# A change to a kernel

A Trainium2 kernel in raw Bass. Each change is traced through the code before it is run; then its result is given, and at the end why.

## The inputs

From the reference program:

~~~python
D_MODEL = 1024
BATCH = 1
SEQ = 512
DEPTH = 1
MEM_LEN = 256
HEAD_DIM = 64
NSA_HEADS = 16
NSA_KV_GROUPS = 4
NSA_HPG = NSA_HEADS // NSA_KV_GROUPS
CMP_LEN = 32
CMP_STRIDE = 16
CMP_HIDDEN = 256
SEL_BLOCK = 64
SEL_TOPK = 8
WINDOW = 512
Q_BLOCK = 128
ROPE_THETA = 500000.0
ROPE_DIM = HEAD_DIM // 4
RNN_WIDTH = D_MODEL
RNN_BLOCKS = 16
RNN_BLOCK_DIM = RNN_WIDTH // RNN_BLOCKS
CONV_WIDTH = 4
RGLRU_C = 8.0
XATTN_HEADS = 4
XATTN_WIDTH = XATTN_HEADS * HEAD_DIM
D_FF = 4 * D_MODEL
N_BRANCHES = 3
RMS_EPS = 1e-6
NSA_Q = NSA_HEADS * HEAD_DIM
NSA_KV = NSA_KV_GROUPS * HEAD_DIM
NSA_GATES = NSA_HEADS * 3
IN_WIDTHS = (NSA_Q, NSA_KV, NSA_KV, NSA_KV, NSA_KV, NSA_KV, NSA_KV, NSA_GATES,
             RNN_WIDTH, RNN_WIDTH, XATTN_WIDTH, N_BRANCHES * D_MODEL)
D_IN = sum(IN_WIDTHS)
DEPTH_2 = 2
SSM_WIDTH = 512
SSM_GROUP = 16
SSM_GROUPS = SSM_WIDTH // SSM_GROUP
SSM_STATE = 64
LOG_DT_MIN = math.log(1e-3)
LOG_DT_MAX = math.log(1e-1)
ATTN_HEADS = 8
D_FF_2 = 2816
def setup_inputs(seed=0):
    out = dict(first_inputs(seed))
    for name, value in second_inputs(seed + 1).items():
        if name != "x":
            out[name + "_2"] = value
    return out
def setup_inputs(seed=0):
    import zlib
    import numpy as np
    out = dict(_drawn_inputs(seed))
    spreads = {}
    factors = {'g_mix': 7.248,
     'cmp_pos_k': 8.0,
     'cmp_pos_v': 28.111,
     'b_rg_a': 8.0,
     'b_rg_i': 8.0,
     'g_mem': 8.0,
     'g_mlp': 2.957,
     'g_final': 2.69,
     'mod_b_2': 2.959,
     'norm_pre_2': 4.381,
     'norm_post_2': 5.799,
     'ssm_a_re_2': 64.0,
     'ssm_a_im_2': 12.371,
     'ssm_log_dt_2': 17.417,
     'ssm_b_re_2': 22.168,
     'ssm_b_im_2': 27.854,
     'ssm_c_re_2': 24.095,
     'ssm_c_im_2': 24.708}
    for name, (base, spread) in spreads.items():
        noise = np.random.default_rng([zlib.crc32(name.encode()), seed]).standard_normal(out[name].shape)
        drawn = base * np.exp(spread * noise) if base else spread * noise
        out[name] = __import__('jax').numpy.asarray(drawn.astype(out[name].dtype))
    for name, factor in factors.items():
        out[name] = (out[name] * factor).astype(out[name].dtype)
    return out
~~~

## The kernel

This version passes the check below. Parts that the changes do not touch are left out, as marked.

~~~python
import itertools
import math
from contextlib import ExitStack
import numpy as np
import concourse.bass as bass
from concourse import mybir
F32 = mybir.dt.float32
F32R = mybir.dt.float32r
BF16 = mybir.dt.bfloat16
ALU = mybir.AluOpType
ACT = mybir.ActivationFunctionType
AX = mybir.AxisListType
# ... lines 13 to 20 left out
def _cols(table, items):
    at = 0
    for name, n in items:
        table[name] = (at, n)
# ... lines 25 to 31 stand in the diff
                 ("fb", 16), ("are", 64), ("aim", 64), ("ldt", 64), ("pos_k", 16), ("pos_v", 16)])
class Done:
    def __init__(self, tag, sem, marks):
        self.tag, self.sem, self.n, self.marks = tag, sem, 0, marks
    def up(self, *names):
        self.n += 1
        for x in names:
            self.marks[x] = (self.tag, self.n)
        return self.sem, 1
    def note(self, *names):
        for x in names:
            self.marks[x] = (self.tag, self.n)
# ... lines 44 to 46 left out
    def __init__(self, name, srcs, kts, w, tok=False, n=512, nt=4, raw=False, ring=True, wide=False):
        self.name, self.srcs, self.kts, self.w, self.tok, self.n, self.raw = name, srcs, kts, w, tok, n, raw
# ... lines 49 to 71 left out
def plan(A, ssm_in, ssm_out):
    S = []
# ... lines 74 to 112 left out
    before = None
# ... lines 114 to 117 left out
        st.split = []
# ... lines 119 to 125 left out
        st.first = not st.raw and (before is None or before.raw)
        before = st
# ... lines 128 to 132 left out
def program(nc, A, out, marks_in):
    marks = {}
    ctx = ExitStack()
    with ctx:
        def sb(name, shape, dt=F32):
            return ctx.enter_context(nc.sbuf_tensor(name, shape, dt))
        def sem(name):
            return ctx.enter_context(nc.semaphore(name))
        TE, AC, DV, PO = [Done(x, sem(f"{x}_done"), marks) for x in ("pe", "act", "dve", "pool")]
        dones = {d.tag: d for d in (TE, AC, DV, PO)}
        def at(*name):
            if marks_in is None:
                return TE.sem, 1
            tag, n = marks_in[name]
            return dones[tag].sem, n
# ... lines 148 to 150 left out
        hT = sb("hT", [128, 8, 512])
        XH = sb("XH", [128, 8, 512], F32R)
        XL = sb("XL", [128, 8, 512], F32R)
        wslots = [sb(f"w{i}", [128, 2048]) for i in range(3)]
        whl = [(sb(f"wh{i}", [128, 2048], F32R), sb(f"wl{i}", [128, 2048], F32R)) for i in range(2)]
        with nc.sbuf_tensor("rows0", [128, 512], F32R) as rows0, nc.sbuf_tensor("rows1", [128, 512], F32R) as rows1, \
                nc.sbuf_tensor("pick", [128, 8, 128], F32R) as pick:
            pass
        mreg = sb("mreg", [128, 2304])
# ... lines 160 to 170 stand in the diff
        with nc.sbuf_tensor("HH", [128, 8, 512], F32R) as HH, nc.sbuf_tensor("HL", [128, 8, 512], F32R) as HL, \
                nc.sbuf_tensor("YT", [128, 8, 512], F32) as YT:
            pass
        with nc.sbuf_tensor("lower", [128, 4096], F32), nc.sbuf_tensor("GH", [128, 4, 512], F32R) as GH, \
                nc.sbuf_tensor("GL", [128, 4, 512], F32R) as GL:
# ... lines 176 to 178 left out
        banks = [pall[:, 512 * i:512 * i + 512] for i in range(8)]
# ... lines 180 to 188 left out
        st_of, stages = plan(A, ssm_in, ssm_out)
        def c(name, a=0, b=None, rows=128):
            o, n = CF[name]
            return cf[0:rows, o + a:o + (n if b is None else b)]
# ... lines 193 to 195 left out
        def p(name, i=0, n=1, rows=128):
            o, _ = PR[name]
            return pr[0:rows, o + i:o + i + n]
# ... lines 199 to 204 left out
        def last_mm(name):
            return at("mm", st_of[name].o[-1][-1])
        def newc(i, n=8):
            return cols[:, 64 + i:64 + i + n]
# ... lines 209 to 240 left out
        memT = big(6144, 8, 256)
# ... lines 242 to 249 left out
        Y = YT[:, :, :]
# ... lines 251 to 289 left out
        def barrier(own, eng, i):
            own.note(("bar", i, own.tag))
            eng.wait_ge(*own.now())
            for d in dones.values():
                if d is not own and (marks_in is None or marks_in[("bar", i, d.tag)][1] > 0):
                    eng.wait_ge(*at("bar", i, d.tag))
# ... lines 296 to 354 left out
        def _(pe):
# ... lines 356 to 374 left out
            def tokens(s, x, k, t):
                if s.name[0] == "u":
                    return x[:, k, t::4]
                return x[:, k, t * 128:t * 128 + 128]
            def wide_gemm(s, xh, xl, xw):
                tiles = s.o[0] + s.o[1]
                for t, half in ((0, 0), (1, 0), (0, 1), (1, 1), (2, 1), (3, 1), (2, 0), (3, 0)):
                    o = tiles[t]
                    if (t, half) in ((0, 0), (0, 1)):
                        pe.wait_ge(*at("lo", s.b[half]))
                    first = half == (0, 0, 1, 1)[t]
# ... lines 386 to 399 stand in the diff
                        yield False
                    else:
                        x.then_inc(*TE.up(("mm", o), *([("split_free", s.split[0]), ("split_free", s.split[0] + 2)]
# ... lines 403 to 407 left out
            def gemm(s, xh, xl=None, xw=None):
# ... lines 409 to 411 left out
                kts, w, n = s.kts, s.w, s.n
                for g, b in enumerate(s.b):
                    if s.raw:
                        pe.wait_ge(w_landed[b % 3], 16 * (b // 3 + 1))
                        hi = wslots[b % 3]
# ... lines 417 to 428 stand in the diff
                                if s.raw:
                                    x = mm(dst, xh[:, k, t * 128:t * 128 + 128], hi[:, cs], start=k == 0, stop=fin)
                                else:
                                    th, tl = tokens(s, xh, k, t), tokens(s, xl, k, t)
# ... lines 433 to 435 left out
                            else:
                                dst, cs = banks[o % 2][0:s.m, 0:n], slice(k * w + t * 128, k * w + t * 128 + s.m)
# ... lines 438 to 450 left out
            def run(s, xh, xl=None, xw=None, after=None):
                for whole in gemm(s, xh, xl, xw):
                    if whole:
# ... lines 454 to 469 stand in the diff
                    pe.wait_ge(*at("rope_out", r - 2))
# ... lines 471 to 503 left out
                values(n - 1, units[n - 1])
# ... lines 505 to 511 stand in the diff
            def rope_after(first):
                count = [first]
                def after():
                    if count[0] > first:
                        rot(count[0] - 1, 512, (count[0] - 1) % 2)
                    count[0] += 1
# ... lines 518 to 571 left out
                    x = nc.tensor.transpose(banks[b][0:64, i * 128:(i + 1) * 128], PcS[:, 64 * i:64 * i + 64], c("ident"))
# ... lines 573 to 663 left out
            count = [0]
            def after_r():
                if count[0]:
                    gates(count[0] - 1)
                count[0] += 1
            run(st_of["r"], XH, XL, None, after_r)
# ... lines 670 to 676 stand in the diff
                next(job)
            pe.wait_ge(*at("ev", st_of["mv"].o[-1][-1]))
            attend([cross_unit(n) for n in range(16)], job)
            barrier(TE, pe, "cross")
# ... lines 681 to 687 left out
                x.then_inc(*TE.up(("xo", j)))
# ... lines 689 to 729 stand in the diff
                spread(("y", r), 512)
                if r != (1, 2):
                    h_sums(r)
            def ffn(l, f):
                r = (l, 2 * f)
                i = 2 * l + f
                pre(r)
                extra = ssm_build(l) if f == 0 else iter(())
                def after():
                    next(extra, None)
                for q in range(3):
                    run(st_of[("in", i, q)], XH, XL, xw(r) if q == 0 else None, after)
                    run(st_of[("out", i, q)], HH, HL, hw(i, q), after)
                post(r)
# ... lines 744 to 804 left out
                    x = nc.tensor.transpose(banks[7][:, j * 64:(j + 1) * 64], ty[:, 7 - j, :], c("ident")[0:64, 0:64])
# ... lines 806 to 833 left out
            def key_scores(l, n):
                pr, kb = n // 4, n % 4
                q0 = 128 * kb
                pair = [banks[2 + 2 * (n % 3) + par] for par in range(2)]
# ... lines 838 to 849 left out
            def key_values(l, n):
# ... lines 851 to 853 left out
                if kb == 0 and pr >= 2:
                    pe.wait_ge(*at("gl", l, "a", pr - 2))
                pe.wait_ge(*at("weights", l, n, 1))
                for par in range(2):
                    h = 2 * pr + par
# ... lines 859 to 864 stand in the diff
                pre(r)
                jobs = {"u": gemm(st_of[("u", l)], XH, XL, xw(r)), "f": gemm(st_of[("f", l)], XH, XL),
                        "v": gemm(st_of[("mv", l)], XH, XL)}
# ... lines 868 to 878 left out
                tiles = itertools.count()
                def turn_f():
# ... lines 881 to 887 left out
                    if tile == 8:
                        pe.wait_ge(*at("log_f", l))
# ... lines 890 to 896 stand in the diff
                    x = nc.tensor.transpose(banks[4][:, 8 * t:8 * t + 8], tmps[6][0:8, t * 128:(t + 1) * 128],
                                            c("ident")[0:8, 0:8])
                x.then_inc(*TE.up(("cum_turn", l)))
                run(st_of[("mk", l)], XH, XL)
                for what, n in FOX_STEPS:
# ... lines 902 to 905 left out
                    elif what == "t":
                        if n < 16:
                            key_scores(l, n)
# ... lines 909 to 915 stand in the diff
                ffn(l, 1)
        @block.scalar
        def _(act):
# ... lines 919 to 925 left out
            def hi(s, g):
# ... lines 927 to 943 left out
            def run(s, fn):
                for _ in evict(s, fn):
                    pass
            def nothing(at_, o, bank):
                pass
            def squares(r, src, n, wait=None):
                for k in range(8):
                    if wait is not None:
                        wait(k)
                    if k >= 4:
                        act.wait_ge(*at("sq_mm", r, k - 4))
                    actf(tmps[k % 4][:, 0:n], src(k), ACT.Square).then_inc(*AC.up(("sq", r, k)))
# ... lines 956 to 964 stand in the diff
                actf(dst[:, k, :], x, ACT.Copy).then_inc(*AC.up(("xh", r, k)))
            squares("mix", lambda k: hT[:, k, :], 512)
# ... lines 967 to 973 stand in the diff
                    actf(dst(j), bank[:, 0:dst(j).shape[-1]], ACT.Copy).then_inc(*AC.up(("ev", o)))
                return fn
            run(st_of["v"], copy_to(lambda j: V[:, j, :]))
            def g_out(t, o, bank):
                act.wait_ge(*at("mm", o))
                actf(tmps[6][0:48, :], bank[0:48, :], ACT.Copy).then_inc(*AC.up(("ev", o), ("g_raw",)))
            run(st_of["g"], g_out)
            def rope_in(first, scale):
                def fn(j, o, bank):
                    r = first + j
                    act.wait_ge(*at("mm", o))
                    if r >= 2:
                        act.wait_ge(*at("rope_out", r - 2))
                    actf(tmps[2 * (r % 2)][:, :], bank[:, :], ACT.Copy, scale=scale).then_inc(
                        *AC.up(("ev", o), ("rope_in", r)))
# ... lines 989 to 1152 left out
            barrier(AC, act, "cross")
            for j in range(8):
                act.wait_ge(*at("xo", j))
                actf(yx[:, j, :], banks[3 + j % 2][:, :], ACT.Copy).then_inc(*AC.up(("yx", j)))
            for _ in job:
                pass
# ... lines 1159 to 1171 stand in the diff
            for q in range(4):
                def up_out(j, o, bank):
# ... lines 1174 to 1178 left out
                    actf(tmps[j % 3][:, :], bank[:, :], ACT.Relu).then_inc(*AC.up(("ev", o), ("relu", q, j)))
                    if j >= 1:
                        h_high(("mlp", q), j - 1, tmps[3 + (j - 1) % 3], at("squared", q, j - 1))
                    if j == 7:
                        h_high(("mlp", q), 7, tmps[3 + 7 % 3], at("squared", q, 7))
# ... lines 1184 to 1220 stand in the diff
                w = [tmps[5][:, 32 * i:32 * i + 32] for i in range(12)]
                dt, th, T_, s1, s2 = w[1], w[2], w[4], w[7], w[8]
# ... lines 1223 to 1278 left out
            def ffn(l, f, before):
                r = (l, 2 * f)
                i = 2 * l + f
                pre(r, before)
                extra = ssm_build(l) if f == 0 else iter(())
                for q in range(3):
                    def in_out(at_, o, bank):
                        j = 2 * (at_ // 4) + at_ % 2
                        if at_ % 4 < 2:
                            act.wait_ge(*at("mm", o))
                            if j >= 4:
                                act.wait_ge(*at("hl", i, q, j - 4))
                            actf(tmps[j % 4][:, :], bank[:, :], ACT.Silu).then_inc(*AC.up(("ev", o), ("silu", i, q, j)))
                        else:
                            h_high((i, q), j, tmps[j % 4], at("gu", i, q, j))
                        next(extra, None)
                    if q > 0:
                        act.wait_ge(*last_mm(("out", i, q - 1)))
                    run(st_of[("in", i, q)], in_out)
                    def y_out(j, o, bank):
                        if q == 0:
                            act.wait_ge(*at("mm", o))
                            actf(Y[:, j, :], bank[:, :], ACT.Copy).then_inc(*AC.up(("ev", o), ("y0", i, j)))
                        if q == 2:
                            y_square(r, j, at("y_new", i, j))
# ... lines 1304 to 1311 stand in the diff
                    act.wait_ge(*at("mm", o))
                    if at_ == 0:
                        act.wait_ge(*at("ssm_tables", l))
                    actf(ut[:, :, at_, :], bank[:, :].rearrange("p (g n) -> p g n", g=32), ACT.Copy).then_inc(*AC.up(("ev", o)))
                def f_out(j, o, bank):
                    act.wait_ge(*at("mm", o))
                    actf(tmps[6][0:8, :], bank[0:8, :], ACT.Copy).then_inc(*AC.up(("ev", o), ("f_in", l)))
# ... lines 1319 to 1365 left out
                    def fn(j, o, bank):
                        act.wait_ge(*at("mm", o))
                        actf(dst[:, j, :], bank[:, :], ACT.Copy, scale=scale).then_inc(*AC.up(("ev", o)))
# ... lines 1369 to 1430 left out
        def _(dve):
# ... lines 1432 to 1438 left out
            def own():
                dve.wait_ge(*DV.now())
# ... lines 1441 to 1489 left out
            def lo(s, g):
                b, i = s.b[g], s.split[g]
                dve.wait_ge(*at("hi", b))
                h, low = whl[i % 2]
# ... lines 1494 to 1508 left out
            def run(s, fn=None):
                for whole in evict(s, fn):
# ... lines 1511 to 1532 stand in the diff
                dve.wait_ge(*at("rot", r))
# ... lines 1534 to 1536 left out
            def k_out(r):
                rope(r, 512, r % 2, c("ropeS"))
                dst = (ksd, kwd)[r // 2]
# ... lines 1540 to 1710 left out
            run(st_of["r"], r_out)
# ... lines 1712 to 1720 stand in the diff
            def m_out(at_, o, bank):
# ... lines 1722 to 1751 left out
            barrier(DV, dve, "cross")
# ... lines 1753 to 1755 left out
            def add_h(j, o, bank):
# ... lines 1757 to 1777 stand in the diff
                own()
                ts(gc, mc[:, 8:16], 1.0, None, ALU.add).then_inc(*DV.up())
# ... lines 1780 to 1797 stand in the diff
                ts(gc, mc[:, 16:24], res, None, ALU.mult).then_inc(*DV.up())
# ... lines 1799 to 1819 stand in the diff
                w = [tmps[5][:, 32 * i:32 * i + 32] for i in range(12)]
                def pw(i):
                    return tmps[5][:, 384 + 32 * i:416 + 32 * i] if i < 4 else tmps[6][:, 32 * i - 128:32 * i - 96]
                ar, dt, th, q, T_, em, rr, s1, s2, c1, t, d2 = w
                nre, nim, ai = w[3], w[1], w[2]
                AI = p("aim", 32 * l, 32)
                sg, nsg = c("sgn"), c("nsgn")
                def slot():
# ... lines 1828 to 1833 stand in the diff
                slot()
                yield
                own()
                ts(q, th, 1.0 / (2 * math.pi), 12582912.0, ALU.mult, ALU.add).then_inc(*DV.up())
# ... lines 1838 to 2033 left out
            def ffn(l, f):
                r = (l, 2 * f)
                i = 2 * l + f
                pre(r)
                extra = ssm_build(l) if f == 0 else iter(())
                for q in range(3):
                    def in_out(at_, o, bank):
                        j = 2 * (at_ // 4) + at_ % 2
                        if at_ % 4 >= 2:
                            dve.wait_ge(*at("mm", o))
                            dve.wait_ge(*at("silu", i, q, j))
                            tt(tmps[j % 4][:, :], tmps[j % 4][:, :], bank[:, :], ALU.mult).then_inc(
                                *DV.up(("gu", i, q, j), ("ev", o)))
                        next(extra, None)
                    def y_out(j, o, bank):
                        if q > 0:
                            dve.wait_ge(*at("mm", o))
                            tt(Y[:, j, :], Y[:, j, :], bank[:, :], ALU.add).then_inc(
                                *DV.up(("ev", o), *([("y_new", i, j)] if q == 2 else [])))
                        next(extra, None)
                    run(st_of[("in", i, q)], in_out)
                    run(st_of[("out", i, q)], y_out)
                for _ in extra:
                    pass
                post(r, 0.5)
# ... lines 2059 to 2120 left out
                    v.tensor_tensor_scan(tmps[5][0:8, :], c("one", rows=8).to_broadcast([8, 512]), banks[3][0:8, :], 0.0,
                                         ALU.mult, ALU.add).then_inc(*DV.up())
# ... lines 2123 to 2171 left out
        def _(pool):
# ... lines 2173 to 2175 left out
            def own():
                pool.wait_ge(*PO.now())
            def low(r, k, x, *free):
                for f in free:
                    pool.wait_ge(*f)
                pool.wait_ge(*at("xh", r, k))
                tt(XL[:, k, :], x, XH[:, k, :].bitcast(F32), ALU.subtract).then_inc(*PO.up(("xl", r, k)))
            def rope_c(r, n, t, C):
                pool.wait_ge(*at("rope_in", r))
                if r != "kc" and r >= 2:
                    pool.wait_ge(*at("rope_out", r - 2))
# ... lines 2187 to 2194 stand in the diff
            rope_c("kc", 124, 0, c("cmpC"))
            barrier(PO, pool, "cmp")
            pool.wait_ge(*last_mm("gr"))
            for x in ncolT:
                gp.memset(x.bitcast(F32), 0.0).then_inc(*PO.up(("ncol_zero",)))
# ... lines 2200 to 2213 left out
            def m_out(at_):
# ... lines 2215 to 2220 left out
                elif b == 2:
                    pool.wait_ge(*at("gated", at_))
                    own()
                    tt(ym[:, j, :], yrnn[:, j, :], qT[:, j, :], ALU.add).then_inc(*PO.up())
                    own()
                    tt(ym[:, j, :], ym[:, j, :], yx[:, j, :], ALU.add).then_inc(*PO.up(("ym", j)))
            barrier(PO, pool, "cross")
            for at_ in range(8, 24):
# ... lines 2229 to 2237 stand in the diff
                pool.wait_ge(*at("hh", *name, j))
                tt(HL[:, j, :], t[:, :], HH[:, j, :].bitcast(F32), ALU.subtract).then_inc(*PO.up(("hl", *name, j)))
            for q in range(4):
                for j in range(8):
                    pool.wait_ge(*at("relu", q, j))
                    own()
                    tt(tmps[3 + j % 3][:, :], tmps[j % 3][:, :], tmps[j % 3][:, :], ALU.mult).then_inc(
                        *PO.up(("squared", q, j)))
# ... lines 2246 to 2258 stand in the diff
                    own()
                    tt(tmps[4][:, :], tmps[4][:, :], tmps[j % 2][:, :], ALU.add).then_inc(
                        *PO.up(("y_add", r, j), *([("y_acc", r)] if j == 6 else [])))
            def ffn(l, f):
                r = (l, 2 * f)
                i = 2 * l + f
                for q, nk in enumerate((8, 8, 6)):
# ... lines 2266 to 2272 stand in the diff
                pool.wait_ge(*last_mm(("out", 2 * l, 2)))
                pool.wait_ge(*at("post", (l, 0), "dve"))
                own()
                for i in range(2):
                    gp.memset(S8[i].rearrange("p (g c) -> p g c", g=8)[:, :, 0:1], 0.0).then_inc(*PO.up(("ssm_zero", l)))
# ... lines 2278 to 2297 left out
                for j in range(8):
# ... lines 2299 to 2303 left out
                    tt(mg[:, j, :], ya[:, j, :], yb[:, j, :], ALU.add).then_inc(*PO.up(("mg", l, j)))
# ... lines 2305 to 2311 stand in the diff
def _consts():
    cf = np.zeros((128, NCF), np.float32)
    def put(name, v):
# ... lines 2315 to 2321 stand in the diff
    put("sgn", np.where(np.arange(128) < 64, 1.0, -1.0)[:, None])
    put("nsgn", np.where(np.arange(128) < 64, -1.0, 1.0)[:, None])
    inv = (1.0 / (np.float32(500000.0) ** (np.arange(0, 16, 2, dtype=np.float32) / np.float32(16)))).astype(np.float32)
    def rope(pos):
        ang = (pos.astype(np.float32)[:, None] * inv[None, :]).astype(np.float32)
        C = np.ones((128, len(pos)), np.float32)
        S = np.zeros((128, len(pos)), np.float32)
# ... lines 2329 to 2333 left out
    C, S = rope(np.arange(512))
    put("ropeC", C)
    put("ropeS", S)
    C, S = rope(np.arange(NCMP) * 16 + 31)
    put("cmpC", np.tile(C, (1, 4)))
    put("cmpS", np.tile(S, (1, 4)))
# ... lines 2340 to 2371 left out
def _layout(I):
# ... lines 2373 to 2376 left out
    def put(name, v, i=0):
        o, _ = PR[name]
        pr[0:v.shape[0], o + i:o + i + v.shape[1]] = v
# ... lines 2380 to 2424 left out
    mk = f("w_mem_kv")[0]
# ... lines 2426 to 2437 left out
    S = lambda fn: np.stack([fn(l) for l in range(2)])
# ... lines 2439 to 2477 left out
~~~

## The check

Each version is built for the chip and then run in the instruction-level simulator with its race detector on. The run must end, and the outputs must be finite and agree with the reference within bounds. A version can fail by a data race, a semaphore race, a deadlock, NaN or inf, wrong values, a read of memory that it has not written, or a refusal by the build. The simulator fills memory that was never written with NaN and refuses most reads of bytes that still belong to an earlier tile.

## Change 1, to the kernel above

~~~diff
--- before.py
+++ after.py
@@ -25,7 +25,7 @@
         at += n
     return at
 NCF = _cols(CF, [("ident", 128), ("ropeC", 512), ("ropeS", 512), ("rot", 128), ("cmpC", 124), ("cmpS", 124),
-                 ("padmax", 4), ("padscale", 4), ("cnt", 4), ("ones", 128), ("one", 1), ("mcol", 1), ("eps", 1), ("sgn", 1), ("nsgn", 1)])
+                 ("padmax", 4), ("padscale", 4), ("cnt", 4), ("one", 1), ("mcol", 1), ("eps", 1), ("sgn", 1), ("nsgn", 1)])
 NCB = _cols(CB, [("ident", 128), ("causal", 128), ("cmask", 256)])
 NPR = _cols(PR, [("g_mix", 8), ("g_mlp", 8), ("g_final", 8), ("g_mem", 8), ("conv_w", 32), ("conv_b", 8),
                  ("b_a", 8), ("b_i", 8), ("lam", 8), ("mod_b", 144), ("npre", 48), ("npost", 48), ("c", 8),
@@ -160,11 +160,10 @@
         mslots = [mreg[:, 768 * i:768 * i + 768] for i in range(2)]
         macc = mreg[:, 1536:2304]
         modc = [sb(f"modc{i}", [128, 24]) for i in range(6)]
-        tall = sb("tmps", [128, 7 * 512])
-        tmps = [tall[:, 512 * i:512 * i + 512] for i in range(7)]
-        with nc.sbuf_tensor("crow", [128, 512], F32R) as crow:
+        with nc.sbuf_tensor("tmps_low", [128, 7 * 512], F32), nc.sbuf_tensor("crow", [128, 512], F32R) as crow:
             pass
-        rst = sb("rst", [128, 512])
+        tall = sb("tmps", [128, 8 * 512])
+        tmps = [tall[:, 512 * i:512 * i + 512] for i in range(8)]
         rcol = sb("rcol", [128, 4])
         cols = sb("cols", [128, 400])
         st = sb("st", [128, 80])
@@ -386,14 +385,23 @@
                     if first and o >= 2:
                         pe.wait_ge(*at("ev", o - 2))
                     hi, lo = whl[s.split[half] % 2]
+                    early = xw is not None and first and t < 2
                     for k in range(4):
                         if xw is not None and t == 0:
-                            pe.wait_ge(*xw(4 * half + k))
+                            pe.wait_ge(*xw("h" if early else "l", 4 * half + k))
                         th, tl = tokens(s, xh, 4 * half + k, t), tokens(s, xl, 4 * half + k, t)
                         cs, dst, fin = slice(512 * k, 512 * k + 512), banks[o % 2][:, :], not first and k == 3
                         mm(dst, th, hi[:, cs], start=first and k == 0, stop=False)
-                        mm(dst, th, lo[:, cs], start=False, stop=False)
-                        x = mm(dst, tl, hi[:, cs], start=False, stop=fin)
+                        x = mm(dst, th, lo[:, cs], start=False, stop=False)
+                        if not early:
+                            x = mm(dst, tl, hi[:, cs], start=False, stop=fin)
+                    if early and t == 1:
+                        for t0 in range(2):
+                            for k in range(4):
+                                if t0 == 0:
+                                    pe.wait_ge(*xw("l", k))
+                                mm(banks[tiles[t0] % 2][:, :], tokens(s, xl, k, t0), hi[:, 512 * k:512 * k + 512], start=False,
+                                   stop=False)
                     if first:
                         if t == 3:
                             x.then_inc(*TE.up(("split_free", s.split[1])))
@@ -417,12 +425,33 @@
                     else:
                         pe.wait_ge(*at("lo", b))
                         hi, lo = whl[s.split[g] % 2]
+                    if xw is not None and g == 0 and not s.raw and s.name[0] != "ao":
+                        o0, tiles = s.o[g][0], [(t, banks[o % 2][:, 0:n]) for t, o in enumerate(s.o[g])]
+                        for o in s.o[g]:
+                            if o >= 2:
+                                pe.wait_ge(*at("ev", o - 2))
+                        for k in range(kts):
+                            pe.wait_ge(*xw("h", k))
+                            for t, dst in tiles:
+                                cs = slice(k * w + t * 128, k * w + t * 128 + 128)
+                                mm(dst, hi[:, cs], xh[:, k, :], start=k == 0, stop=False)
+                                mm(dst, lo[:, cs], xh[:, k, :], start=False, stop=False)
+                        for t, dst in tiles:
+                            yield False
+                            yield False
+                            for k in range(kts):
+                                pe.wait_ge(*xw("l", k))
+                                cs = slice(k * w + t * 128, k * w + t * 128 + 128)
+                                x = mm(dst, hi[:, cs], xl[:, k, :], start=False, stop=k == kts - 1)
+                            x.then_inc(*TE.up(("mm", o0 + t), *([("split_free", s.split[g])] if t else [])))
+                            yield True
+                        continue
                     for t, o in enumerate(s.o[g]):
                         if o >= 2:
                             pe.wait_ge(*at("ev", o - 2))
                         for k in range(kts):
                             if xw is not None and g == 0 and t == 0:
-                                pe.wait_ge(*xw(k))
+                                pe.wait_ge(*xw("l", k))
                             fin = k == kts - 1
                             if s.tok:
                                 dst, cs = banks[o % 2][:, 0:w], slice(k * w, (k + 1) * w)
@@ -454,16 +483,21 @@
                         if after is not None:
                             after()
                         tick()
+            def token_sums(bank, squares, n, first, last):
+                for i in range(n // 128):
+                    x = mm(bank[:, i:i + 1], squares[:, i * 128:(i + 1) * 128], c("mcol"), start=first and i == 0,
+                           stop=last and i == n // 128 - 1, skip_group_check=True)
+                return x
             def square_sums(r, n):
                 for k in range(8):
                     pe.wait_ge(*at("sq", r, k))
-                    for i in range(n // 128):
-                        x = mm(banks[3][:, i:i + 1], tmps[k % 4][:, i * 128:(i + 1) * 128], c("mcol"),
-                               start=k == 0 and i == 0, stop=k == 7 and i == n // 128 - 1, skip_group_check=True)
-                    x.then_inc(*TE.up(("sq_mm", r, k)))
+                    token_sums(banks[3], tmps[k % 4], n, k == 0, k == 7).then_inc(*TE.up(("sq_mm", r, k)))
             def spread(r, n):
-                pe.wait_ge(*at("diag", r))
-                mm(banks[4][:, 0:n], c("ones"), tmps[4][:, 0:n], start=True, stop=True).then_inc(*TE.up(("spread", r)))
+                pe.wait_ge(*at("inverse", r))
+                for i in range(n // 128):
+                    x = mm(banks[4][:, i * 128:(i + 1) * 128], rcol[:, i:i + 1].to_broadcast([128, 128]), c("ident"), start=True,
+                           stop=True)
+                x.then_inc(*TE.up(("spread", r)))
             def rot(r, n, b):
                 pe.wait_ge(*at("rope_in", r))
                 if r >= 2:
@@ -505,7 +539,7 @@
             square_sums("mix", 512)
             spread("mix", 512)
             def xw(r):
-                return lambda k: at("xl", r, k)
+                return lambda part, k: at("x" + part, r, k)
             run(st_of["v"], XH, XL, xw("mix"))
             run(st_of["g"], XH, XL)
             rots = []
@@ -670,7 +704,7 @@
             gates(7)
             square_sums("mem", 256)
             spread("mem", 256)
-            run(st_of["mk"], memT, None, lambda k: at("mem_n", k))
+            run(st_of["mk"], memT, None, lambda part, k: at("mem_n", k))
             run(st_of["mv"], memT)
             job = gemm(st_of["m"], XH, XL)
             for _ in range(6):
@@ -689,41 +723,34 @@
             for whole in job:
                 if whole:
                     tick()
-            run(st_of["o"], XH, XL, xw("merge"))
-            barrier(TE, pe, "o")
-            square_sums("mlp", 512)
+            def sums_after(r):
+                tile = itertools.count()
+                def after():
+                    j = next(tile)
+                    for k in ([j - 1] if j else []) + ([7] if j == 7 else []):
+                        pe.wait_ge(*at("sq", r, k))
+                        token_sums(banks[3], tmps[k % 4], 512, k == 0, k == 7).then_inc(*TE.up(("sq_mm", r, k)))
+                return after
+            run(st_of["o"], XH, XL, xw("merge"), sums_after("mlp"))
             spread("mlp", 512)
             def hw(*name):
-                return lambda k: at("hl", *name, k)
+                return lambda part, k: at("h" + part, *name, k)
             for q in range(4):
                 run(st_of[("up", q)], XH, XL, xw("mlp") if q == 0 else None)
-                run(st_of[("dn", q)], HH, HL, hw("mlp", q))
-            barrier(TE, pe, "mlp")
-            square_sums("final", 512)
+                run(st_of[("dn", q)], HH, HL, hw("mlp", q), sums_after("final") if q == 3 else None)
             spread("final", 512)
             while ticks <= 192:
                 tick()
-            barrier(TE, pe, "final")
             def y_sums(r):
                 pe.wait_ge(*at("y_acc", r))
-                for i in range(4):
-                    x = mm(banks[3][:, i:i + 1], tmps[4][:, i * 128:(i + 1) * 128], c("mcol"), start=i == 0, stop=False,
-                           skip_group_check=True)
+                token_sums(banks[3], tmps[4], 512, True, False)
                 pe.wait_ge(*at("y_sq", r, 7))
-                for i in range(4):
-                    x = mm(banks[3][:, i:i + 1], tmps[2][:, i * 128:(i + 1) * 128], c("mcol"), start=False, stop=i == 3,
-                           skip_group_check=True)
-                x.then_inc(*TE.up(("sq_mm", ("y", r), 7)))
+                token_sums(banks[3], tmps[2], 512, False, True).then_inc(*TE.up(("sq_mm", ("y", r), 7)))
             def h_sums(r):
-                for k in range(4):
-                    pe.wait_ge(*at("h_pair", r, k))
-                    for i in range(4):
-                        x = mm(banks[5][:, i:i + 1], tmps[2 * (k % 2)][:, i * 128:(i + 1) * 128], c("mcol"),
-                               start=k == 0 and i == 0, stop=k == 3 and i == 3, skip_group_check=True)
-                    x.then_inc(*TE.up(("h_sum", r, k)))
+                for k in range(8):
+                    pe.wait_ge(*at("h_sq", r, k))
+                    token_sums(banks[5], tmps[k % 4], 512, k == 0, k == 7).then_inc(*TE.up(("h_sum", r, k)))
             def pre(r):
-                if r == (0, 0):
-                    square_sums(("pre", r), 512)
                 spread(("pre", r), 512)
             def post(r):
                 y_sums(r)
@@ -859,6 +886,7 @@
                     x = mm(fox_bank(l, pr)[64 * par:64 * par + 64, 128 * kb:512], Vt[:, kb, h * 64:h * 64 + 64],
                            tmps[2 * (n % 2) + par][:, 128 * kb:512], start=kb == 0, stop=kb == 3)
                 x.then_inc(*TE.up(("key_values", l, n)))
+            h_sums("final")
             for l in range(2):
                 ffn(l, 0)
                 r = (l, 1)
@@ -890,7 +918,7 @@
                         for t in range(4):
                             x = nc.tensor.transpose(banks[3][0:8, t * 128:(t + 1) * 128], newc(8 * t, 8), c("ident"))
                         x.then_inc(*TE.up(("f_turn", l)))
-                run(st_of[("glu", l)], GH, GL, lambda k: at("gl", l, "y", k), turn_f)
+                run(st_of[("glu", l)], GH, GL, lambda part, k: at("g" + part, l, "y", k), turn_f)
                 run(st_of[("mq", l)], XH, XL)
                 pe.wait_ge(*at("cum", l))
                 for t in range(4):
@@ -909,7 +937,7 @@
                         if 1 <= n < 17:
                             key_values(l, n - 1)
                 pe.wait_ge(*at("gl", l, "a", 2))
-                run(st_of[("ao", l)], GH, GL, lambda k: at("gl", l, "a", k))
+                run(st_of[("ao", l)], GH, GL, lambda part, k: at("g" + part, l, "a", k))
                 run(st_of[("mg", l)], XH, XL)
                 run(st_of[("mo", l)], XH, XL, xw(("mg", l)))
                 post(r)
@@ -956,9 +984,17 @@
             def root(r, n, bank=3, done=None):
                 act.wait_ge(*(done or at("sq_mm", r, 7)))
                 actf(rcol[:, 0:n // 128], banks[bank][:, 0:n // 128], ACT.Sqrt, bias=c("eps")).then_inc(*AC.up(("root", r)))
-                act.wait_ge(*at("spread", r))
-                act.wait_ge(*at("rst_old", r))
-                actf(rst[:, 0:n], banks[4][:, 0:n], ACT.Copy).then_inc(*AC.up(("rst", r)))
+            def first_root():
+                actf(newc(200, 1), c("eps"), ACT.Sqrt).then_inc(*AC.up())
+            def square_out(r):
+                def fn(j, o, bank):
+                    if j == 0:
+                        first_root()
+                    act.wait_ge(*at("ev", o))
+                    if j >= 4:
+                        act.wait_ge(*at("sq_mm", r, j - 4))
+                    actf(tmps[j % 4][:, :], hT[:, j, :], ACT.Square).then_inc(*AC.up(("sq", r, j)))
+                return fn
             def high(r, k, x, dst, *free):
                 for f in free:
                     act.wait_ge(*f)
@@ -967,7 +1003,7 @@
             root("mix", 512)
             for k in range(8):
                 act.wait_ge(*at("nrm", "mix", k))
-                high("mix", k, tmps[k % 4][:, :], XH)
+                high("mix", k, tmps[k][:, :], XH)
             def copy_to(dst):
                 def fn(j, o, bank):
                     act.wait_ge(*at("mm", o))
@@ -1159,13 +1195,11 @@
             for k in range(8):
                 act.wait_ge(*at("ym", k))
                 high("merge", k, ym[:, k, :], XH, last_mm("m"))
-            run(st_of["o"], nothing)
-            barrier(AC, act, "o")
-            squares("mlp", lambda k: hT[:, k, :], 512)
+            run(st_of["o"], square_out("mlp"))
             root("mlp", 512)
             for k in range(8):
                 act.wait_ge(*at("nrm", "mlp", k))
-                high("mlp", k, tmps[k % 4][:, :], XH, last_mm("o"))
+                high("mlp", k, tmps[k][:, :], XH, last_mm("o"))
             def h_high(name, j, t, wait):
                 act.wait_ge(*wait)
                 actf(HH[:, j, :], t[:, :], ACT.Copy).then_inc(*AC.up(("hh", *name, j)))
@@ -1184,37 +1218,33 @@
                 if q > 0:
                     act.wait_ge(*last_mm(("dn", q - 1)))
                 run(st_of[("up", q)], up_out)
-                run(st_of[("dn", q)], nothing)
-            barrier(AC, act, "mlp")
-            squares("final", lambda k: hT[:, k, :], 512)
+                run(st_of[("dn", q)], square_out("final") if q == 3 else nothing)
             root("final", 512)
-            barrier(AC, act, "final")
             def pre(r, before):
                 mc = modc[3 * r[0] + r[1]]
-                if r == (0, 0):
-                    squares(("pre", r), lambda k: hT[:, k, :], 512)
-                    root(("pre", r), 512)
-                else:
-                    root(("pre", r), 512, 5, at("h_sum", before, 3))
+                root(("pre", r), 512, 5, at("h_sum", before, 7))
                 act.wait_ge(*last_mm({(0, 0): ("up", 3), (1, 0): ("in", 1, 2), (0, 2): ("mo", 0), (1, 2): ("mo", 1),
                                       (0, 1): ("in", 0, 2), (1, 1): ("in", 2, 2)}[r]))
                 for k in range(8):
                     act.wait_ge(*at("nrm", r, k))
-                    actf(XH[:, k, :], tmps[k % 3][:, :], ACT.Identity, bias=mc[:, k:k + 1]).then_inc(*AC.up(("xh", r, k)))
+                    actf(XH[:, k, :], tmps[k][:, :], ACT.Identity, bias=mc[:, k:k + 1]).then_inc(*AC.up(("xh", r, k)))
             def y_square(r, j, wait):
                 t = tmps[4] if j == 0 else tmps[2] if j == 7 else tmps[j % 2]
+                if j == 0:
+                    first_root()
                 act.wait_ge(*wait)
                 if 3 <= j < 7:
                     act.wait_ge(*at("y_add", r, j - 2))
                 actf(t[:, :], Y[:, j, :], ACT.Square).then_inc(*AC.up(("y_sq", r, j)))
             def post(r):
                 root(("y", r), 512)
-                if r == (1, 2):
-                    return
+                if r != (1, 2):
+                    h_squares(r)
+            def h_squares(r):
                 for k in range(8):
                     act.wait_ge(*at("h_new", r, k))
                     if k >= 4:
-                        act.wait_ge(*at("h_sum", r, 0 if k < 6 else 1))
+                        act.wait_ge(*at("h_sum", r, k - 4))
                     actf(tmps[k % 4][:, :], hT[:, k, :], ACT.Square).then_inc(*AC.up(("h_sq", r, k)))
             def ssm_build(l):
                 n = 0
@@ -1304,8 +1334,9 @@
                         next(extra, None)
                     run(st_of[("out", i, q)], y_out)
                 post(r)
+            h_squares("final")
             for l in range(2):
-                ffn(l, 0, (l - 1, 2))
+                ffn(l, 0, (0, 2) if l else "final")
                 r = (l, 1)
                 pre(r, (l, 0))
                 def u_out(at_, o, bank):
@@ -1511,22 +1542,28 @@
                     if whole:
                         tick()
             def rms(r, n):
-                DV.note(("rst_old", r))
                 m = n // 128
                 dve.wait_ge(*at("root", r))
-                v.reciprocal(rcol[:, 0:m], rcol[:, 0:m]).then_inc(*DV.up())
-                own()
-                tt(tmps[4][:, 0:n].rearrange("p (a b) -> p a b", a=m), c("ident").unsqueeze(1).to_broadcast([128, m, 128]),
-                   rcol[:, 0:m].unsqueeze(2).to_broadcast([128, m, 128]), ALU.mult).then_inc(*DV.up(("diag", r)))
-            def norm(r, g):
-                dve.wait_ge(*at("rst", r))
-                for k in range(8):
-                    if k >= 4:
-                        dve.wait_ge(*at("xl", r, k - 4))
-                    stt(out=tmps[k % 4][:, :], in0=hT[:, k, :], scalar=p(g, k), in1=rst[:, :], op0=ALU.mult,
-                        op1=ALU.mult).then_inc(*DV.up(("nrm", r, k)))
-            rms("mix", 512)
-            norm("mix", "g_mix")
+                v.reciprocal(rcol[:, 0:m], rcol[:, 0:m]).then_inc(*DV.up(("inverse", r)))
+                dve.wait_ge(*at("spread", r))
+            def feed(r, gain, low, order):
+                own()
+                for x, k in order:
+                    if x == "h":
+                        stt(out=tmps[k][:, :], in0=hT[:, k, :], scalar=gain(k), in1=banks[4][:, :], op0=ALU.mult,
+                            op1=ALU.mult).then_inc(*DV.up(("nrm", r, k)))
+                    else:
+                        dve.wait_ge(*at("xh", r, k))
+                        low(k)
+            HIGH_FIRST = [("h", k) for k in range(8)] + [("l", k) for k in range(8)]
+            HALF_FIRST = [("h", k) for k in range(4)] + [x for k in range(4) for x in (("l", k), ("h", k + 4))] + [
+                ("l", k) for k in range(4, 8)]
+            def norm(r, g, order):
+                def low(k):
+                    tt(XL[:, k, :], tmps[k][:, :], XH[:, k, :].bitcast(F32), ALU.subtract).then_inc(*DV.up(("xl", r, k)))
+                rms(r, 512)
+                feed(r, lambda k: p(g, k), low, order)
+            norm("mix", "g_mix", HALF_FIRST)
             run(st_of["v"])
             run(st_of["g"])
             def rope(r, n, b, S):
@@ -1712,9 +1749,8 @@
             rnn_scan(7)
             lo(st_of["m"], 0)
             rms("mem", 256)
-            dve.wait_ge(*at("rst", "mem"))
             for k in range(8):
-                stt(out=memT[:, k, :], in0=memT[:, k, :], scalar=p("g_mem", k), in1=rst[:, 0:256], op0=ALU.mult,
+                stt(out=memT[:, k, :], in0=memT[:, k, :], scalar=p("g_mem", k), in1=banks[4][:, 0:256], op0=ALU.mult,
                     op1=ALU.mult).then_inc(*DV.up(("mem_n", k)))
             run(st_of["mk"])
             run(st_of["mv"])
@@ -1757,21 +1793,16 @@
                 dve.wait_ge(*at("mm", o))
                 tt(hT[:, j, :], hT[:, j, :], bank[:, :], ALU.add).then_inc(*DV.up(("ev", o)))
             run(st_of["o"], add_h)
-            barrier(DV, dve, "o")
-            rms("mlp", 512)
-            norm("mlp", "g_mlp")
+            norm("mlp", "g_mlp", HIGH_FIRST)
             for q in range(4):
                 run(st_of[("up", q)])
                 run(st_of[("dn", q)], add_h)
-            barrier(DV, dve, "mlp")
             rms("final", 512)
-            dve.wait_ge(*at("rst", "final"))
             for k in range(8):
-                stt(out=hT[:, k, :], in0=hT[:, k, :], scalar=p("g_final", k), in1=rst[:, :], op0=ALU.mult,
-                    op1=ALU.mult).then_inc(*DV.up())
+                stt(out=hT[:, k, :], in0=hT[:, k, :], scalar=p("g_final", k), in1=banks[4][:, :], op0=ALU.mult,
+                    op1=ALU.mult).then_inc(*DV.up(("h_new", "final", k)))
             while ticks <= 192:
                 tick()
-            barrier(DV, dve, "final")
             def pre(r):
                 idx = 3 * r[0] + r[1]
                 mc, gc = modc[idx], newc(160)
@@ -1780,18 +1811,10 @@
                 own()
                 tt(gc, gc, p("npre", idx * 8, 8), ALU.mult).then_inc(*DV.up())
                 rms(("pre", r), 512)
-                dve.wait_ge(*at("rst", ("pre", r)))
                 def low(k):
-                    dve.wait_ge(*at("xh", r, k))
-                    stt(out=XL[:, k, :], in0=tmps[k % 3][:, :], scalar=mc[:, k:k + 1], in1=XH[:, k, :].bitcast(F32),
+                    stt(out=XL[:, k, :], in0=tmps[k][:, :], scalar=mc[:, k:k + 1], in1=XH[:, k, :].bitcast(F32),
                         op0=ALU.add, op1=ALU.subtract).then_inc(*DV.up(("xl", r, k)))
-                for k in range(8):
-                    own()
-                    stt(out=tmps[k % 3][:, :], in0=hT[:, k, :], scalar=gc[:, k:k + 1], in1=rst[:, :], op0=ALU.mult,
-                        op1=ALU.mult).then_inc(*DV.up(("nrm", r, k)))
-                    if k:
-                        low(k - 1)
-                low(7)
+                feed(r, lambda k: gc[:, k:k + 1], low, HALF_FIRST if r[1] == 1 else HIGH_FIRST)
             def post(r, res):
                 idx = 3 * r[0] + r[1]
                 mc, gc = modc[idx], newc(168)
@@ -1799,21 +1822,14 @@
                 own()
                 tt(gc, gc, p("npost", idx * 8, 8), ALU.mult).then_inc(*DV.up())
                 rms(("y", r), 512)
-                dve.wait_ge(*at("rst", ("y", r)))
-                def pair(k):
-                    a, b = tmps[2 * (k % 2)], tmps[2 * (k % 2) + 1]
-                    dve.wait_ge(*at("h_sq", r, 2 * k + 1))
-                    tt(a[:, :], a[:, :], b[:, :], ALU.add).then_inc(*DV.up(("h_pair", r, k)))
-                for k in range(8):
-                    stt(out=Y[:, k, :], in0=Y[:, k, :], scalar=gc[:, k:k + 1], in1=rst[:, :], op0=ALU.mult,
-                        op1=ALU.mult).then_inc(*DV.up(("y_scaled", r, k)))
-                    if k % 2 or k == 7:
-                        own()
-                        tt(hT[:, k, :], hT[:, k, :], Y[:, k, :], ALU.add).then_inc(*DV.up(("h_new", r, k)))
-                    if r != (1, 2) and k in (2, 4, 6):
-                        pair(k // 2 - 1)
-                if r != (1, 2):
-                    pair(3)
+                own()
+                for k in range(9):
+                    if k < 8:
+                        stt(out=Y[:, k, :], in0=Y[:, k, :], scalar=gc[:, k:k + 1], in1=banks[4][:, :], op0=ALU.mult,
+                            op1=ALU.mult).then_inc(*DV.up(("y_scaled", r, k)))
+                    if k > 0:
+                        dve.wait_ge(*at("y_scaled", r, k - 1))
+                        tt(hT[:, k - 1, :], hT[:, k - 1, :], Y[:, k - 1, :], ALU.add).then_inc(*DV.up(("h_new", r, k - 1)))
                 DV.note(("post", r, "dve"))
             def ssm_build(l):
                 n = 0
@@ -1828,6 +1844,7 @@
                     nonlocal n
                     n += 1
                 v.memset(mt1[:, 0:512], 0.0).then_inc(*DV.up(("zeros", l)))
+                own()
                 ts(ar, p("are", 32 * l, 32), -1e-4, None, ALU.min).then_inc(*DV.up())
                 dve.wait_ge(*at("sin_dt", l))
                 tt(th, AI, dt, ALU.mult).then_inc(*DV.up())
@@ -2187,8 +2204,6 @@
                 tt(tmps[t + 1][:, 0:n], tmps[t][:, 0:n], C, ALU.mult).then_inc(*PO.up(("rope_c", r)))
             gp.memset(kcd[:, :, :], 0.0).then_inc(*PO.up())
             gp.memset(Vcd[:, :, :], 0.0).then_inc(*PO.up(("cmp_zero",)))
-            for k in range(8):
-                low("mix", k, tmps[k % 4][:, :])
             for r in range(12):
                 rope_c(r, 512, 2 * (r % 2), c("ropeC"))
             barrier(PO, pool, "proj")
@@ -2229,9 +2244,6 @@
                 m_out(at_)
             for k in range(8):
                 low("merge", k, ym[:, k, :])
-            barrier(PO, pool, "o")
-            for k in range(8):
-                low("mlp", k, tmps[k % 4][:, :])
             def h_low(name, j, t, *free):
                 for f in free:
                     pool.wait_ge(*f)
@@ -2246,13 +2258,6 @@
                     if j >= 1:
                         h_low(("mlp", q), j - 1, tmps[3 + (j - 1) % 3])
                 h_low(("mlp", q), 7, tmps[3 + 7 % 3])
-            barrier(PO, pool, "mlp")
-            barrier(PO, pool, "final")
-            def post(r):
-                for k in (0, 2, 4, 6):
-                    pool.wait_ge(*at("y_scaled", r, k))
-                    tt(hT[:, k, :], hT[:, k, :], Y[:, k, :], ALU.add).then_inc(*PO.up(("h_new", r, k)))
-                PO.note(("post", r, "pool"))
             def y_adds(r):
                 for j in range(1, 7):
                     pool.wait_ge(*at("y_sq", r, j))
@@ -2266,7 +2271,6 @@
                     for j in range(nk):
                         h_low((i, q), j, tmps[j % 4])
                 y_adds(r)
-                post(r)
             for l in range(2):
                 ffn(l, 0)
                 r = (l, 1)
@@ -2305,7 +2309,6 @@
                 for k in range(8):
                     low(("mg", l), k, mg[:, k, :])
                 y_adds(r)
-                post(r)
                 ffn(l, 1)
             PO.note(("bar", "end", "pool"))
     return marks
@@ -2315,7 +2318,6 @@
         o, n = CF[name]
         cf[:, o:o + n] = v
     put("ident", np.eye(128))
-    put("ones", 1.0)
     put("mcol", 1.0 / 1024)
     put("eps", EPS)
     put("one", 1.0)
~~~

### Trace

1. Hunks in order.
 - `CF` drops `ones`.
 - `rst` goes, `tmps` grows to 8 slots, and `crow` now lies over `tmps[7]`.
 - `wide_gemm` gets `early`; `gemm` gets a two-tile high-first path.
 - `token_sums` is factored out; `spread` multiplies a broadcast `rcol` by `ident` into bank 4.
 - `xw`, `hw` and the `glu`/`ao` lambdas take a part, "h" or "l".
 - `sums_after` puts the bank 3 sums inside `o` and `dn` 3; barriers `o`, `mlp` and `final` go on all four engines.
 - `h_sums` takes eight squares into bank 5, also for "final".
 - ACT: `first_root`, `square_out`, `h_squares`; no `rst` copy.
 - DVE: `rms` waits for `spread`; `feed` and `post` read bank 4 directly, and `feed` writes `tmps[0..7]`.
 - Pool loses its `mix` and `mlp` lows and `post`.

2. Space. `tmps_low` plus `crow` is 7·512 + 512 = 4096 words, and the new `tall` is 8·512 = 4096, the old total. `cf` shrinks by 128 words. `tmps[7]` covers exactly `crow`, where `rst` lay before. No growth.

3. `spread`. With K = 128, M = 128, out[m, n] = Σ_k rcol[k, i]·ident[k, n] = rcol[n, i]: the inverse root of token 128i+n on every partition, as the diagonal form gave. Each of four matmuls has start and stop on its own 128 columns. A later start clears bits over the bank but not data, as the Trainium skill's PSUM page states, so all 512 columns keep their values. Operands are fp32 in SBUF. `rcol` is complete because `pe.wait_ge(*at("inverse", r))` follows the reciprocal.

4. Can `rcol` be overwritten under PE? The next `root` waits for a `sq_mm` or `h_sum` that PE issues after this spread, and matmuls complete in program order by the TensorE page. DVE itself waits for `spread`. Ordered.

5. Bank 4 is now read by DVE for longer. In `feed` the last bank 4 read is h7. PE passes the first stage's opening tiles only after `xl` 7, which follows `xh` 7 and so `nrm` 7; until then it writes banks 0 and 1. For "mem", `mk` waits for every `mem_n`. In `post`, DVE waits for `y_scaled` 7 before the next spread can be reached. Each `stt` has one PSUM input, which VectorE permits.

6. `feed` and `tmps`. HALF_FIRST runs h0..h3, l0, h4, l1, h5, l2, h6, l3, h7, l4..l7. Each low waits `xh` k, and ACT's copy waits `nrm` k, which comes earlier in the list; no cycle. Slots 0..3 held squares, all read before `spread`. Does a later writer hit a slot still being read? `rope_in`, `g_out` and `relu` follow a `mm` that needed every `xl`. Pool's `rope_c` follows `rope_in`. These close the WARs on those slots.

7. `tmps[5]` and `tmps[6]` are also SSM scratch. DVE may enter `ssm_build` before the first tile's matmul finishes. Its first write to `ar` follows the added `own()`, and ACT's read of slot 5 was finished by the wait for `xh` 5. ACT's SSM steps come after a tile's `mm`, hence after all `xl`. At the far end, `for _ in extra: pass` precedes `post`, and the next `feed` follows later roots and spreads.

8. `wide_gemm`. Order (0,0),(1,0),(0,1),(1,1),(2,1),(3,1),(2,0),(3,0). The first two are early: they wait "h" 0..3 and issue high·hi and high·lo. After the second, the block adds low·hi for both tiles, k 0..3, with `hi` still the half 0 slot. Neither has a stop yet; (0,1) and (1,1) finish with k 4..7 after waiting "l". The half 0 `split_free` sits at a later tile. Each product appears once.

9. The two-tile `gemm` path. Does it accumulate correctly? For each tile the start is k = 0, high·hi and high·lo follow for all k, then low·hi stops at the last k. Banks o0%2 and (o0+1)%2 differ for two tiles. `split_free` goes with t = 1. With kts = 8 and a 2048-word slot, w is 256: two tiles for `o`, `up`, `dn`, `in`, `out`.

10. What about `glu`, whose source has four k tiles? With w = 512 a group would hold four tiles, and `pe.wait_ge(*at("ev", o - 2))` would wait on a tile of its own group. `ao` also has four k tiles and is excluded by name. The `glu` width stands in the omitted plan, so this stays an open risk. The `gh` marks are omitted too.

11. `sums_after("mlp")`. After tile 0 nothing; after tile 1, `sq` 0; tile 7, `sq` 6 and 7. `sq` j needs `ev` j, which needs only `mm` j, already issued. ACT's square 4 waits `sq_mm` 0, issued after tile 1. DVE adds tile j before its tick j, and PE's tick j follows only squares up to j−1 (7 at the end), so ticks form no cycle on the printed lines. ACT waiting on DVE inside an eviction has the same shape as `y_square` waiting `y_new`.

12. Removed barriers. `o`: ACT's first square into `tmps[0]` waits `ev` of o tile 0, whose matmul needed all pool lows of "merge", and DVE's `m_out` work precedes `ev`. Bank 3 was read into `yx` by ACT earlier in its queue. `mlp`: `dn` 3's first tile needed every `hl`, so pool's reads of `tmps[0..5]` are over before square_out. `final`: `HH` is rewritten after `root("final")`, past all `dn` matmuls; `HL` follows `hh`. The bank used by PE ticks beside banks 3 and 5 is not printed.

13. `h_squares("final")` waits `h_new` final k, which DVE now marks. PE runs `h_sums("final")` after its last tick, and `root` of pre (0,0) waits `h_sum` 7. At k = 4 ACT waits `h_sum` 0, which needs only `h_sq` 0. Every `before` key has eight marks: "final" and each post but (1,2).

14. `post`. Trips k = 0..8: scale k, wait for `y_scaled` k−1, add into hT k−1. All eight `h_new` are marked, k = 7 in trip 8. `own()` after `rms` covers `gc`. Pool no longer touches hT, and its remaining visible wait names the "dve" mark, which stays.

15. `first_root` writes `cols` column 64+200 = 264, below 400, and nothing printed reads it. Later calls are separated by waits on work that follows the earlier one. Any remaining use of `ones` or `rst` would be in omitted lines.

16. No printed line gives a fault. The riskiest access is the long DVE read of bank 4 beside the writes to `tmps[4..7]`, closed by `dve.wait_ge(*at("spread", r))` and by the "l" waits before any first-stage tile finishes. The unseen `glu` width and tick bank keep some doubt, a deadlock and a race in turn. The forecast is a pass.

Verdict before the run: it passes the check (chance of passing: 79 in 100).

### Result

The version passed the check.

## Why change 1 passed

A near version failed with a data race:

~~~text
RaceCondition: Single-core race (core 0)
READ(GL) without proper synchronization with prior op WRITE(GL) which is DVE instruction #1233, but this READ is only synchronized with DVE instructions through #1232.
Prior Instruction I-24756 : DVE TensorTensor wait:S[act_done]>=911 out=[dt.float32r@GL_set+1536:[[2048, 128], [1, 512]]] in=[dt.float32@pb_set+512:[[4096, 128], [1, 512]], dt.float32@GH_set+1536:[[2048, 128], [1, 512]]] op=AluOpType.subtract  update:S[dve_done]++1
[cut]
~~~

From that version to this one:

~~~diff
--- before.py
+++ after.py
@@ -452,5 +452,5 @@
                         for k in range(kts):
                             if xw is not None and g == 0 and t == 0:
-                                pe.wait_ge(*xw("h", k))
+                                pe.wait_ge(*xw("l", k))
                             fin = k == kts - 1
                             if s.tok:
~~~

The easiest place to break was `gemm`'s unsplit path. The new high-first branch excludes `ao` with `s.name[0] != "ao"`, so `ao` falls through to the old loop. For `ao`, which passes `GL` as `xl`, that loop forms `th, tl = tokens(s, xh, k, t), tokens(s, xl, k, t)` or the non-`tok` equivalent, part of which is left out. It therefore reads the low half inside the first tile. In that loop its only printed wait for the operand is now `pe.wait_ge(*xw("l", k))`, and the lambda passed for `ao` maps this to `at("gl", l, "a", k)`. The subtraction that writes the low half comes after the high half, so the low mark covers both.

The near version waited there on `"h"`. Its message names a read of `GL` unsynchronized with the DVE subtract into `GL_set+1536`, which is k = 3 at 512 words a slice. That read was ordered only through DVE #1232, while the write is #1233. The reader is likely `ao`: the earlier `pe.wait_ge(*at("gl", l, "a", 2))` stops one slice short, and `glu`, if not raw, takes the new branch, which waits `xw("l", k)`. The rule comes from the code and the message: a read of `GL` must follow a wait that proves the write of that slice complete, here on the mark its writer sets. The pass settles nothing about the chip.

The trace in hindsight. The forecast was right, but the trace never tested the place the near version broke. Step 10 says `ao` "is excluded by name" and stops, without following it into the old loop and its `xw("l", k)`. Step 16 instead rests on bank 4.

Step 9 is false in "With kts = 8 ... two tiles for `o`, `up`, `dn`, `in`, `out`": Pool writes `HL` by `enumerate((8, 8, 6))`, so the third `out` has six k tiles, and the widths stand in the omitted plan.

Steps 10 and 12 rested on left-out lines: the `glu` width and the tick bank. The result settles both doubts for the simulator: no deadlock and no race was reported.

To carry over. When one wait is split into a high and a low mark and some stages are excluded from the new branch, follow each excluded stage into the old loop and check that its wait covers every operand it reads.
